# A change to a kernel

A Trainium2 kernel in raw Bass. Each change is traced through the code before it is run; then its result is given, and at the end why.

## The inputs

From the reference program:

~~~python
D_MODEL = 2048
BATCH = 1
SEQ = 256
DEPTH = 1
BLOCK = 128
N_BRANCH = 4
BRANCH_W = D_MODEL // 4
A_HEADS = 4
A_HD = BRANCH_W // (2 * A_HEADS)
B_WIDTH = BRANCH_W
B_BLOCKS = 8
B_CONV = 4
B_C = 8.0
C_HEADS = 4
C_HD = BRANCH_W // C_HEADS
D_HEADS = 8
D_KV = 2
D_GROUP = D_HEADS // D_KV
D_HD = BRANCH_W // D_HEADS
WINDOW = 128
D_FF = -(-8 * D_MODEL // (3 * 256)) * 256
IN_SIZES = (
    2 * A_HEADS * A_HD, 2 * A_HEADS * A_HD, 2 * A_HEADS * A_HD,
    B_WIDTH, B_WIDTH,
    C_HEADS * C_HD, C_HEADS * C_HD, C_HEADS * C_HD, C_HEADS,
    D_HEADS * D_HD, D_KV * D_HD, D_KV * D_HD,
    N_BRANCH * D_MODEL,
)
IN_COLS = sum(IN_SIZES)
RMS_EPS = 1e-6
NEG_INF = -1e30
BLK = 128
EPS = 1e-6
NEG = -1e30
TINY = 1e-30
FORCE = 1e4
A_DILATIONS = (1, 4, 16)
A_WINDOWS = (128, 512, 2048)
A_GROUPS = 3
A_HD_2 = 128
B_HEADS = 16
B_KV = 2
B_REP = B_HEADS // B_KV
B_HD = 64
CMP_LEN = 32
CMP_STRIDE = 16
CMP_HIDDEN = 128
SLC_LEN = 64
N_SEL = 16
WIN = 512
N_BRANCH_2 = 2
def setup_inputs(seed=0):
    out = dict(first_inputs(seed))
    for name, value in second_inputs(seed + 1).items():
        if name != "x":
            out[name + "_2"] = value
    return out
def setup_inputs(seed=0):
    import zlib
    import numpy as np
    out = dict(_drawn_inputs(seed))
    spreads = {}
    factors = {'b_gate': 5.916,
     'diff_lk1': 2.735,
     'diff_lq2': 2.823,
     'diff_subln': 3.683,
     'lru_ba': 8.0,
     'lru_bx': 8.0,
     'swa_sinks': 8.0,
     'norm_ffn': 2.813,
     'norm_mix_2': 6.435,
     'pe_cmp_k_2': 8.0,
     'norm_x_2': 8.0,
     'norm_mem_2': 8.0,
     'norm_ffn_2': 34.68,
     'norm_final_2': 32.313}
    for name, (base, spread) in spreads.items():
        noise = np.random.default_rng([zlib.crc32(name.encode()), seed]).standard_normal(out[name].shape)
        drawn = base * np.exp(spread * noise) if base else spread * noise
        out[name] = jnp.asarray(drawn.astype(out[name].dtype))
    for name, factor in factors.items():
        out[name] = (out[name] * factor).astype(out[name].dtype)
    return out
~~~

## The kernel

This version passes the check below. Parts that the changes do not touch are left out, as marked.

~~~python
from contextlib import ExitStack, contextmanager
from collections import defaultdict
import math
import numpy as np
import concourse.bass as bass
from concourse import mybir
F32 = mybir.dt.float32
BF16 = mybir.dt.bfloat16
F32R = mybir.dt.float32r
I32 = mybir.dt.int32
U32 = mybir.dt.uint32
ALU = mybir.AluOpType
ACT = mybir.ActivationFunctionType
AX = mybir.AxisListType
P = 128
D = 2048
T = 256
KC = D // P
# ... lines 19 to 21 left out
EPS = 1e-6
LAM_INIT = 0.8 - 0.6 * math.exp(-0.0)
RING = 4
HW = D // 2
BRANCHES = 4
N_KEYS = 128
TOPK = 16
# ... lines 29 to 45 left out
def weight_stream():
    full = D
    s = []
    def rows(name, tensor, at, n):
# ... lines 50 to 64 left out
    s.append(("ffn", FT // 2, [(w, k, 2, full) for k in range(2) for w in ("w_ffn_gate", "w_ffn_up")]))
    rows("down", "w_ffn_down", 0, FT)
    s.append(("dil", 1, [("w_in_2", b + 4 * g + h, 0, full) for h in range(4) for g in range(3) for b in (V2, Q2, K2)]))
    def gate2(n, j):
        return ("w_in_2", GATES2 + KC * n + j, 0, full)
    up_a = [("w_up_2", (4 * a, 4, 0, 512), 0, full) for a in range(4)]
    up_b = [("w_up_2", (2 * u, 2, 512, 1536), 0, full) for u in range(8)]
    s.append(("nsa_kv", 1, [("w_in_2", BKV2 + k, 0, full) for k in (0, 1, 3, 2, 5, 4)] + [gate2(0, j) for j in range(4)]))
    s.append(("nsa", 1, [x for p in range(8) for x in [("w_in_2", BQ2 + p, 0, full)] +
              ([gate2(0, 4 + 3 * p + t) for t in range(3)] if p < 4 else
# ... lines 75 to 82 stand in the diff
        e = half * HALF
        s.append((f"u{half}", HALF // 8, [("expert_u_2", e + k, 8, full) for k in range(8)]))
        rows(f"v{half}", "expert_v_2", e, HALF)
    return s
class Counts:
    def __init__(self, engine, sems, found):
# ... lines 89 to 92 left out
    def at(self, key, more=0):
        v = self.n[key] + more
        per = self.per.get(key, 0)
        return v if self.turn is None or not per else self.turn * per + v
    def up(self, key):
        self.n[key] += 1
        self.last = key
        return self.sems[key], 1
    def next(self, key, unit=1):
        self.n["got " + key] += 1
        v = self.at("got " + key)
        return self.sems[key], v * unit
    def own(self):
        return self.sems[self.last], self.at(self.last)
# ... lines 107 to 128 left out
def hold(eng, sem, value):
    if not isinstance(value, int) or value > 0:
        eng.wait_ge(sem, value)
LOOP_COUNTS = {
# ... lines 133 to 155 left out
    "DVE v1": {"lo": 8, "got land0": 1, "got land1": 1, "got land2": 1, "got land3": 1, "xkl_ready": 4, "got xkh_ready": 4},
}
def build(nc, dram, out):
    found = {}
    stream = weight_stream()
    names = [s[0] for s in stream]
    ctx = ExitStack()
    with ctx:
        S = {}
# ... lines 165 to 171 stand in the diff
            sem(*[f"{what}_{e}{b}" for what in ("full", "free") for e in "av"])
        sem("act", "dve", "pool")
        sem("xh_ready", "xl_ready", "sq_ready", "tmp_ready", "h_ready", "src_ready", "rs_var", "rs_std")
        sem("scored", "exped", "normed", "gate_ready", "gate_free", "conv_ready", "small_hi", "small_lo")
        sem("lru_exp", "lru_m", "lru_s", "lsm_a", "lsm_b", "lsm_c", "cum_ready")
        sem("a_ms", "a_sd", "a_y", "cmp_in", "cmp_hid", "cmp_s", "kv_ready")
        sem("top_m", "top_e", "idx_ready", "lr_ready", "er_ready", "oh_ready", "g1_staged", "g1_out0", "g1_out1", "g1_in0", "g1_in1", "gbuf_free", "w1_free", "lam_a", "lam_b", "masks_free", "out_ready", "y_ready", "xkh_ready", "xkl_ready", "kv2_ready")
        sem("spread", "a_ready")
# ... lines 180 to 185 left out
        ps = ctx.enter_context(nc.psum_tensor("ps", [P, 8, 512], F32))
        hT = sb("hT", [P, KC, T])
# ... lines 188 to 190 left out
        xh, xl = x2[:, :, 0, :], x2[:, :, 1, :]
        raw = sb("raw", [P, RING, D])
        wh = sb("wh", [P, 4, HW], F32R)
        wl = sb("wl", [P, 4, HW], F32R)
        par = sb("par", [P, N_PARAMS])
        ident = sb("ident", [P, P])
        ones = sb("ones", [P, P])
# ... lines 198 to 205 left out
        rstd = sb("rstd", [P, T])
        small = sb("small", [P, 64])
        nmax = sb("nmax", [P, 8])
        ssum = sb("ssum", [P, 8])
        rinv = sb("rinv", [P, 8])
        arena0 = nc.sbuf_base + (192 - nc.sbuf_base) % 256
        arena_bytes = (nc.sbuf_usable_end - arena0) // 64 * 64 - 64
        def at(name, kb, shape, dt=F32):
            size = int(np.prod(shape[1:])) * (2 if dt == BF16 else 4)
            assert kb * 1024 + size <= arena_bytes, (name, kb, size, arena_bytes)
            return nc.alloc_sbuf_tensor_at(name, shape, dt, offset=arena0 + int(kb * 1024))
        y2 = at("y2", 0, [P, 16, 2, T], F32R)
        yh, yl = y2[:, :, 0, :], y2[:, :, 1, :]
        tmp = at("tmp", 32, [P, KC, T])
# ... lines 220 to 227 left out
        pr = at("pr", 32, [P, 4, 2, T])
        pt = at("pt", 40, [P, 4, 512])
        qs = at("qs", 48, [P, 3, T])
# ... lines 231 to 237 left out
        vt = at("vt", 80, [P, T])
# ... lines 239 to 261 left out
        f_h = at("f_h", 81, [P, 4 * KC], F32R)
        f_l = at("f_l", 81.25, [P, 4 * KC], F32R)
        mix2 = at("mix2", 66, [P, KC, T])
        gt_b = at("gt_b", 24, [P, 8, T])
        gt_c = at("gt_c", 50, [P, 4, T])
# ... lines 267 to 273 stand in the diff
        ag = at("ag", 0, [P, HALF, T])
        e1t = rstd
        e2t = at("e2t", 64, [P, T])
        g_t = at("g_t", 65, [P, T])
        oh_l = at("oh_l", 66, [P, 2, 4, P])
# ... lines 279 to 300 left out
        def p_col(name, j=0, n=1):
            o, w = PARAMS[name]
            return par[:, o + j:o + j + n]
# ... lines 304 to 310 left out
        def reg(b):
            return ps[:, b, 0:T]
# ... lines 313 to 320 left out
        def _(sp):
# ... lines 322 to 329 left out
            def send(chunk, turn, ordinal, slot):
                tensor, first, step, width = chunk
                if not isinstance(ordinal, int) or ordinal >= RING:
                    sp.wait_ge(S["hi"], 2 * ordinal - 2 * RING + 2)
                    sp.wait_ge(S["lo"], 2 * ordinal - 2 * RING + 2)
                src = dram[tensor]
                if isinstance(first, tuple):
                    t0, n, c0, c1 = first
                    src = src[t0:t0 + n, :, c0:c1].rearrange("t p w -> p t w")
                    sp.dma_start(raw[:, slot, :].rearrange("p (t w) -> p t w", t=n), src).then_inc(S[f"land{slot}"], 16)
                    return
                idx = first + (step * turn if step else 0)
                src = src[idx] if isinstance(idx, int) else src[bass.ds(idx, 1)].rearrange("o p w -> (o p) w")
                sp.dma_start(raw[:, slot, 0:width], src).then_inc(S[f"land{slot}"], 16)
# ... lines 344 to 355 left out
            sp.dma_start(out, tmp[:]).then_inc(S["out_done"], 16)
            sp.wait_ge(S["out_done"], 16)
        @block.tensor
        def _(pe):
            k = Counts("PE", S, found)
            mm = nc.tensor.matmul
            fresh = []
            def reserve(*banks):
                for b in banks:
                    for e in "av":
                        key = f"full_{e}{b}"
                        if k.held.get(key, 0) != k.n[key]:
                            hold(pe, S[f"free_{e}{b}"], k.at(key))
                            k.held[key] = k.n[key]
            def unit():
                pe.wait_ge(S["hi"], k.at("begun", 1))
                pe.wait_ge(S["lo"], k.at("begun", 1))
                return k.n["begun"] % 4
            def high():
                pe.wait_ge(S["hi"], k.at("begun", 1))
                return k.n["begun"] % 4
            def low():
                pe.wait_ge(S["lo"], k.at("begun"))
            def begin(ins, first):
                if first:
                    ins.then_inc(*k.up("begun"))
# ... lines 382 to 388 stand in the diff
                    j = high()
# ... lines 390 to 404 stand in the diff
                m.then_inc(*k.up(f"full_a{b}"))
            def parts_T(parts):
                kc = 0
                for b, y0, nk in parts:
                    reserve(b)
                    o = reg(b)
                    for n in range(nk):
                        if kc % 8 == 0:
# ... lines 413 to 418 left out
                    m.then_inc(*k.up(f"full_v{b}"))
# ... lines 420 to 426 left out
            def rows(first, last):
                x = k.n["got xkl_ready"] % 2
                pe.wait_ge(*k.next("xkl_ready"))
                for t0 in range(0, KC, 8):
                    j = high()
                    for t in range(t0, t0 + 8):
                        o = ps[:, t // 2, (t % 2) * T:(t % 2 + 1) * T]
                        c = slice(t % 8 * P, (t % 8 + 1) * P)
                        begin(mm(o, wh[:, j, c], xkh[:, x, :], start=first and t % 2 == 0, stop=False,
                                 skip_group_check=True), t % 8 == 0)
                        mm(o, wh[:, j, c], xkl[:, x, :], start=False, stop=False, skip_group_check=True)
                    low()
                    for t in range(t0, t0 + 8):
                        o = ps[:, t // 2, (t % 2) * T:(t % 2 + 1) * T]
                        c = slice(t % 8 * P, (t % 8 + 1) * P)
                        m = mm(o, wl[:, j, c], xkh[:, x, :], start=False, stop=last,
                               skip_group_check=True)
                        if last and t % 2 == 1:
                            m.then_inc(*k.up(f"full_v{t // 2}"))
            def residual(name, n):
                reserve(*range(8))
                rows(True, False)
                rows(False, False)
                if n > 4:
                    with k.loop(name, pe, n // 4 - 1):
                        for _ in range(4):
# ... lines 453 to 465 stand in the diff
                reserve(b)
                pe.wait_ge(*k.next("small_lo"))
                for kc in range(KC):
                    c, o = slice(kc * width, (kc + 1) * width), ps[0:width, b, 0:T]
                    mm(o, wh_s[:, c], xh[:, kc, :], start=kc == 0, stop=False)
                    mm(o, wh_s[:, c], xl[:, kc, :], start=False, stop=False)
                    m = mm(o, wl_s[:, c], xh[:, kc, :], start=False, stop=kc == KC - 1)
                m.then_inc(*k.up(f"full_a{b}"))
            def small_turn(b, width, reader):
# ... lines 475 to 478 left out
                m.then_inc(*k.up(f"full_{reader}{b}"))
            def staged(*banks):
                reserve(*banks)
            def qk(b, q, key, lo=0, hi=P, more=None):
                reserve(b)
                for i in range(2):
                    o = ps[:, b, i * T:(i + 1) * T]
                    m = mm(o, q[lo:hi, i * P:(i + 1) * P], key[lo:hi, :], start=True, stop=more is None)
                    if more is not None:
                        m = more(o)
                m.then_inc(*k.up(f"full_v{b}"))
            BLOCKS = ((0, 0), (1, 0), (1, 1), (0, 1))
            def turn_probs(maps, n_blocks=3):
                for m in maps:
                    reserve(2 + m)
                    for n, (i, kt) in enumerate(BLOCKS[:n_blocks]):
                        ins = nc.tensor.transpose(ps[:, 2 + m, n * P:(n + 1) * P],
                                                  pr[:, m, i, kt * P:(kt + 1) * P], ident[:])
                    ins.then_inc(*k.up(f"full_a{2 + m}"))
# ... lines 498 to 500 left out
            pe.wait_ge(S["table_ready"], 1)
            sum_squares()
            normed_x()
            for ct in range(4):
# ... lines 505 to 507 left out
                if ct == 0:
                    pe.wait_ge(S["gates_in"], 16)
# ... lines 510 to 679 left out
            def nsa_values(g):
                reserve(6)
                for hh in range(2):
# ... lines 683 to 685 left out
                    m = mm(o, vcd[0:C_CMP, g, :], ptc[0:C_CMP, hh, :], start=False, stop=True,
                           skip_group_check=True)
                m.then_inc(*k.up("full_v6"))
            for pair in range(8):
# ... lines 690 to 698 left out
                for hh in range(2):
# ... lines 700 to 702 left out
                    m.then_inc(*k.up(f"full_v{6 + hh}"))
# ... lines 704 to 723 left out
            def fill_up(u):
                parts_T([(b, 4, 8) for b in UP_BANKS[u % 2]])
                marks["up_b", u] = k.n[f"full_v{UP_BANKS[u % 2][1]}"]
            pe.wait_ge(S["y_ready"], 28)
            k.n["got y_ready"] = 28
            fill_up(0)
            fill_up(1)
            tile_T(1)
            tile_T(0)
# ... lines 733 to 766 stand in the diff
            pe.wait_ge(S["keys_in"], 16)
            def keys_of(h):
                reserve(2)
                for i in range(2):
                    for side in range(2):
                        c = (2 * i + side) * P
                        m = mm(ps[:, 2, c:c + P], qt[:, h % 2, side, i * P:(i + 1) * P], keysT[:, side, :],
# ... lines 774 to 776 left out
            def route(n):
# ... lines 778 to 785 left out
                m.then_inc(*k.up(f"full_v{b}"))
# ... lines 787 to 792 left out
            for c in range(HALF):
# ... lines 794 to 797 left out
                if c == ROUTE_ROW - 2:
                    pe.wait_ge(*k.next("idx_ready"))
                    for n, src in enumerate((etab[:, :, 0, :], etab[:, :, 1, :], wts[:])):
# ... lines 801 to 803 left out
                        m.then_inc(*k.up(f"full_v{3 + n}"))
# ... lines 805 to 814 left out
        def _(act):
            k = Counts("ACT", S, found)
            f = nc.scalar.activation
            def own():
                act.wait_ge(*k.own())
            def take(b):
                act.wait_ge(S[f"full_a{b}"], k.at(f"free_a{b}", 1))
            def flag(key):
                own()
                f(small[:, 60:61], ones[:, 0:1], ACT.Copy).then_inc(*k.up(key))
            def half(free=False, width=HW):
                u = k.n["hi"]
                ring = u // 2 % RING
                if u % 2 == 0:
                    act.wait_ge(*k.next(f"land{ring}", 16))
                if not free and u >= 4:
                    hold(act, S["begun"], k.at("hi", -2))
                c = u % 2 * HW
                f(wh[:, u % 4, 0:width], raw[:, ring, c:c + width], ACT.Copy).then_inc(*k.up("hi"))
            def split(free=False, width=HW):
                half()
                half(free, width)
            def done(b, meanwhile=None):
                half()
                if meanwhile is not None:
                    meanwhile()
                take(b)
                half(True)
            def gate(n, j, meanwhile=None):
                b = 0 if j % 2 else 1
                done(b, meanwhile)
                f(gt1[:, j % 8, :], reg(b), ACT.Sigmoid, bias=p_col("b_gate", KC * n + j)).then_inc(*k.up(f"free_a{b}"))
                if j % 4 == 3:
                    flag("gate_ready")
            def mixed_in(n, q, meanwhile=None):
                half()
                if meanwhile is not None:
                    meanwhile()
                act.wait_ge(S["full_v3"], marks["wb", n, q])
                half(True)
            def done_v(b, count):
                half()
                act.wait_ge(S[f"full_v{b}"], count)
                half(True)
            def xsplit(src, n, begun):
# ... lines 860 to 870 stand in the diff
                            xsplit(src, i * 4 + (2 + j), k.at("hi", -3))
                for j in range(2):
                    split()
                    xsplit(src, n - 2 + j, k.at("hi", -3))
                if more:
                    split()
            def norm(src, arrived=None, parts=True):
                for q in range(4):
                    c = slice(4 * q, 4 * q + 4)
                    if arrived is None:
                        act.wait_ge(*k.next("h_ready"))
                    elif q < len(arrived):
                        act.wait_ge(*arrived[q])
                    f(tmp[:, c, :], src[:, c, :], ACT.Square).then_inc(*k.up("sq_ready"))
                act.wait_ge(*k.next("rs_var"))
                f(rstd[:], rstd[:], ACT.Sqrt).then_inc(*k.up("rs_std"))
                if parts:
                    for q in range(4):
                        c = slice(4 * q, 4 * q + 4)
                        act.wait_ge(*k.next("tmp_ready"))
                        f(xh[:, c, :], tmp[:, c, :], ACT.Copy).then_inc(*k.up("xh_ready"))
            def evac(b, dst, scale=None):
                take(b)
                src = ps[:, b, 0:T]
                if scale is None:
                    f(dst, src, ACT.Copy).then_inc(*k.up(f"free_a{b}"))
                else:
                    f(dst, src, ACT.Copy, scale=scale).then_inc(*k.up(f"free_a{b}"))
            def flat(t):
                return t.rearrange("p a b -> p (a b)")
            def exps(maps, joint=False):
                for m in maps:
                    for i in range(2):
                        bias = nmax[:, i:i + 1] if joint else nmax[:, 2 * m + i:2 * m + i + 1]
                        ins = f(pr[:, m, i, :], pr[:, m, i, :], ACT.Exp, bias=bias,
                                accum_out=ssum[:, 2 * m + i:2 * m + i + 1])
                        last = m == maps[-1] and i == 1
                        ins.then_inc(*k.up("exped" if last else "act"))
            def probs_out(maps, n_blocks=3):
                for m in maps:
                    take(2 + m)
                    w = n_blocks * P
                    f(pt[:, m, 0:w], ps[:, 2 + m, 0:w], ACT.Copy).then_inc(*k.up(f"free_a{2 + m}"))
            act.wait_ge(S["params_in"], 16)
            act.wait_ge(S["table_ready"], 1)
# ... lines 916 to 1088 left out
            def nsa_out():
                probs_out([0, 1, 2, 3])
                take(7)
                f(flat(ptc[0:C_CMP, :, :]), ps[0:C_CMP, 7, :], ACT.Copy).then_inc(*k.up("free_a7"))
            def first_exps():
                act.wait_ge(*k.next("scored"))
                f(sc[:, :, :, 0:C_CMP], sc[:, :, :, 0:C_CMP], ACT.Exp).then_inc(*k.up("act"))
                for m in range(2):
                    for i in range(2):
                        f(pr[:, m, i, :], pr[:, m, i, :], ACT.Exp, bias=nmax[:, 2 * m + i:2 * m + i + 1],
                          accum_out=ssum[:, 2 * m + i:2 * m + i + 1]).then_inc(*k.up("act"))
# ... lines 1100 to 1131 left out
            def up_done(u):
                done_v(UP_BANKS[u % 2][1], marks["up_b", u])
            for u in range(2):
                up_done(u)
            act.wait_ge(*k.next("gate_free"))
            for j in (12, 13):
                done(1 - j % 2)
# ... lines 1139 to 1170 stand in the diff
            def keys_out(h):
                take(2)
                f(svs[:, h, :], ps[:, 2, :], ACT.Copy).then_inc(*k.up("free_a2"))
            for h in range(8):
                for side in range(2):
                    done(side)
                    evac(side, qt[:, h % 2, side])
                if h:
                    keys_out(h - 1)
            def weigh_hots(n):
                act.wait_ge(*k.next("er_ready"))
                for s in range(4):
                    o = oh_g[:, n % 2, s, :]
                    f(o, o, ACT.Copy, scale=g_t[:, 4 * n + s:4 * n + s + 1]).then_inc(*k.up("act" if s < 3 else "lr_ready"))
            def stage_out(n):
# ... lines 1186 to 1188 left out
                act.wait_ge(S[f"free_v{b}"], marks["route", n])
# ... lines 1190 to 1236 left out
        def _(dve):
            k = Counts("DVE", S, found)
            v = nc.vector
            def own():
                dve.wait_ge(*k.own())
            def take(b):
                dve.wait_ge(S[f"full_v{b}"], k.at(f"free_v{b}", 1))
            def flag(key):
                own()
                v.memset(small[:, 63:64], 0.0).then_inc(*k.up(key))
            def step(ins):
                ins.then_inc(*k.up("dve"))
                own()
            def half(width=HW):
                u = k.n["lo"]
                ring = u // 2 % RING
                if u % 2 == 0:
                    dve.wait_ge(*k.next(f"land{ring}", 16))
                dve.wait_ge(S["hi"], k.at("lo", 1))
                c = u % 2 * HW
                v.tensor_tensor(wl[:, u % 4, 0:width], raw[:, ring, c:c + width], wh[:, u % 4, 0:width].bitcast(F32),
                                ALU.subtract).then_inc(*k.up("lo"))
            def split(width=HW):
                half()
                half(width)
            def xsplit(src, n):
                x = k.n["xkl_ready"] % 2
# ... lines 1264 to 1274 stand in the diff
                            xsplit(src, i * 4 + (2 + j))
                for j in range(2):
                    split()
                    xsplit(src, n - 2 + j)
                if more:
                    split()
                for b in range(8):
                    take(b)
                    h = hT[:, 2 * b:2 * b + 2, :]
                    v.tensor_tensor(h, h, ps[:, b, :].rearrange("p (a t) -> p a t", a=2),
                                    ALU.add).then_inc(*k.up(f"free_v{b}"))
                    if b % 2:
                        flag("h_ready")
            def norm(src, gain, dst=None):
                take(0)
                v.tensor_scalar(rstd[:], ps[:, 0, 0:T], 1.0 / D, EPS, ALU.mult, ALU.add)\
                    .then_inc(*k.up("free_v0"))
                flag("rs_var")
                dve.wait_ge(*k.next("rs_std"))
                step(v.reciprocal(rstd[:], rstd[:]))
                def lower(q):
                    c = slice(4 * q, 4 * q + 4)
                    dve.wait_ge(*k.next("xh_ready"))
                    v.tensor_tensor(xl[:, c, :], tmp[:, c, :], xh[:, c, :].bitcast(F32),
                                    ALU.subtract).then_inc(*k.up("xl_ready"))
                for q in range(4):
                    for kc in range(4 * q, 4 * q + 4):
                        o = tmp if dst is None else dst
                        v.scalar_tensor_tensor(o[:, kc, :], src[:, kc, :], p_col(gain, kc), rstd[:],
                                               ALU.mult, ALU.mult).then_inc(*k.up("dve"))
                    if dst is None:
                        flag("tmp_ready")
                        if q:
                            lower(q - 1)
                    elif dst is src:
                        flag("h_ready")
                if dst is None:
                    lower(3)
            def slope(i):
                return p_col("slopes", i) if isinstance(i, int) else p_dyn("slopes", i)
            def score(m, mask, slope_col):
                take(2 + m)
                v.scalar_tensor_tensor(pr[:, m], mask, slope_col, ps[:, 2 + m, :].rearrange("p (i s) -> p i s", i=2),
                                       ALU.mult, ALU.add).then_inc(*k.up(f"free_v{2 + m}"))
            def bring_max(n, key="scored"):
                own()
                v.tensor_reduce(nmax[:, 0:2 * n], pr[:, 0:n].rearrange("p m i s -> p (m i) s"), AX.X, ALU.max,
                                negate=True).then_inc(*k.up(key))
            def normalise(n, key="normed"):
                rows = pr[:, 0:n].rearrange("p m i s -> p (m i) s")
                v.tensor_tensor(rows, rows, rinv[:, 0:2 * n].unsqueeze(2).to_broadcast([P, 2 * n, T]),
                                ALU.mult).then_inc(*k.up(key))
            def take_y(b, n, lo=0):
                take(b)
                src = ps[:, b, 0:T]
# ... lines 1330 to 1408 left out
                v.tensor_copy(ysb[:], ps[:, 6, 0:T].rearrange("p (i e) -> p i e", i=2)).then_inc(*k.up("free_v6"))
# ... lines 1410 to 1430 left out
                v.tensor_tensor(pr[:, 0], pr[:, 0], pr[:, 1], ALU.add).then_inc(*k.up("normed"))
# ... lines 1432 to 1483 left out
                    v.tensor_copy(cumq[:, 0:8], ps[:, 7, 0:8]).then_inc(*k.up("free_v7"))
# ... lines 1485 to 1542 left out
            for h in range(4):
# ... lines 1544 to 1551 left out
                v.tensor_reduce(nmax[:, 0:2], pr[:, 0:3].rearrange("p m i s -> p i m s"), AX.XY, ALU.max,
                                negate=True).then_inc(*k.up("scored"))
# ... lines 1554 to 1561 left out
            def blocks_in(kv, pe_name):
                for h in range(2):
                    r = slice(64 * h, 64 * h + 64)
                    src = kcx[r, kv].rearrange("p g (c b) -> p b g c", b=16)
# ... lines 1566 to 1635 left out
            def mixed_a(a):
                dve.wait_ge(*k.next("gate_ready"))
                for t in range(4):
                    b, m = 2 + t, mix2[:, 4 * a + t, :]
                    take(b)
                    v.tensor_tensor(m, reg(b), m, ALU.mult).then_inc(*k.up(f"free_v{b}"))
            def mixed_b(u):
                dve.wait_ge(*k.next("gate_ready"))
                for t, b in enumerate(UP_BANKS[u % 2]):
                    j = 2 * u + t
                    take(b)
                    v.tensor_tensor(mtmp[:], reg(b), gate_b(j), ALU.mult).then_inc(*k.up(f"free_v{b}"))
                    own()
                    step(v.tensor_tensor(mix2[:, j, :], mix2[:, j, :], mtmp[:], ALU.add))
            for pair in range(8):
# ... lines 1651 to 1655 left out
                half()
                nsa_probs(pair)
                half()
                half()
                if pair >= 4:
                    mixed_a(pair - 4)
                half()
            split()
# ... lines 1664 to 1669 stand in the diff
                mixed_b(u)
            flag("gate_free")
            split()
            split()
            split()
# ... lines 1675 to 1706 stand in the diff
            def own_then_max():
                own()
                v.memset(small[:, 62:63], 0.0).then_inc(*k.up("dve"))
            def first8(rows, vals, n):
                own_then_max()
                for r in range(n):
                    v.max(vals[:, r, 0:8], rows[:, r, :]).then_inc(*k.up("dve"))
                own()
            def without8(rows, scratch, vals, idx, n):
                own_then_max()
                for r in range(n):
                    v.max_index(idx[:, r, 0:8], vals[:, r, 0:8], rows[:, r, :]).then_inc(*k.up("dve"))
                    v.match_replace(scratch[:, r, :], vals[:, r, 0:8], rows[:, r, :], -3e38).then_inc(*k.up("dve"))
# ... lines 1720 to 1734 left out
            def search(part, h):
# ... lines 1736 to 1750 left out
                elif part == 5:
                    next8(cand2, ctop, cidx, 2)
                    v.tensor_tensor(wts[:, :, h * TOPK:(h + 1) * TOPK], ctop[:],
                                    ctop[:, :, 0:1].to_broadcast([P, 2, TOPK]), ALU.subtract).then_inc(*k.up("dve"))
# ... lines 1755 to 1791 left out
            for c in range(ROUTE_ROW):
# ... lines 1793 to 1797 left out
                elif c == ROUTE_ROW - 3:
                    dve.wait_ge(*k.next("top_e"))
                    for i in range(2):
                        row = wts[:, i, :].rearrange("p (h s) -> p h s", s=TOPK)
# ... lines 1802 to 1848 left out
        def _(pool):
# ... lines 1850 to 1857 left out
            g.memset(ones[:], 1.0).then_inc(*k.up("pool"))
# ... lines 1859 to 1878 left out
            g.memset(rstd[:, 0:1], 0.0).then_inc(S["table_ready"], 1)
# ... lines 1880 to 1882 left out
                       allow_small_or_imprecise_dtypes=True).then_inc(*k.up("pool"))
                select(nd2[:, j], NEG, 0, [[P, 2], [-1, T]], 1)
            select(nd2[:, 0], NEG, P, [[-P, 2], [1, T]], -1)
            pool.wait_ge(*k.own())
            g.iota(dist_i[:], [[P, 2], [-1, T]], base=0, channel_multiplier=1).then_inc(S["table_ready"], 1)
# ... lines 1888 to 1898 stand in the diff
            for turn in range(2):
                pool.wait_ge(S[f"g1_out{turn}"], 16 * 8)
            for r in range(8):
                pool.wait_ge(S["gbuf_free"], r + 1)
                g.dma_start(gbuf[:, r % 2], g1[:, :, P * r:P * r + P].rearrange("k p w -> p k w")).then_inc(S[f"g1_in{r % 2}"], 16)
# ... lines 1904 to 1910 left out
def layout(x):
# ... lines 1912 to 1927 left out
        "w_xq_2": _tiles(x["w_xq_2"][0]),
        "w_xkv_2": _tiles(x["w_xkv_2"][0]),
# ... lines 1930 to 1949 left out
    def row(v):
# ... lines 1951 to 1955 left out
    parts = {
# ... lines 1957 to 1970 left out
def kernel(**inputs):
# ... lines 1972 to 1975 left out
    dram = {name[3:]: nc.dram_tensor(name, a.shape, F32, kind="ExternalInput").ap() for name, a in arrays.items()}
# ... lines 1977 to 1981 left out
~~~

## The check

Each version is built for the chip and then run in the instruction-level simulator with its race detector on. The run must end, and the outputs must be finite and agree with the reference within bounds. A version can fail by a data race, a semaphore race, a deadlock, NaN or inf, wrong values, a read of memory that it has not written, or a refusal by the build. The simulator fills memory that was never written with NaN and refuses most reads of bytes that still belong to an earlier tile. The race detector takes semaphore waits and drains, with what follows from them, as order. Queue order serves between TensorE's matmuls and transposes, except in the row-tile case below; on another engine it does not order a compute instruction's write after an earlier compute instruction's read, whatever the distance. It also counts as data races, when nothing orders them, two engines on one PSUM bank and 32-partition quadrant, reads included; two matmuls from different row tiles of one tiling mode into one bank and quadrant; and two Pool instructions in which different Q7 cores both read or both write the same 16 partitions, the cores being counted from each operand's start partition. A wait on an engine's compute instruction covers its earlier compute instructions. Most reads of SBUF or PSUM bytes last written under another tensor's name are refused, padding included.

## Change 1, to the kernel above

~~~diff
--- before.py
+++ after.py
@@ -75,8 +75,8 @@
                [gate2(1, 2 * p - 8), gate2(1, 2 * p - 7), up_a[p - 4]])] + [gate2(1, j) for j in range(8, 12)]))
     s.append(("mix2", 1, up_b[0:2] + [gate2(1, 12), gate2(1, 13)] + up_b[2:3] + [gate2(1, 14), gate2(1, 15)] + up_b[3:8]))
     rows("out2", "w_out_2", 0, KC)
-    s.append(("mem_kv", 1, [("w_xkv_2", b + k, 0, full) for k in range(4) for b in (4, 0)]))
-    s.append(("cross", 1, [("w_xq_2", k, 0, full) for k in range(4)]))
+    s.append(("mem_kv", 1, [("w_xkv_2", k, 0, full) for k in (0, 1, 2, 3, 4, 5)]))
+    s.append(("cross", 1, [("w_xq_2", k, 0, full) for k in range(4)] + [("w_xkv_2", k, 0, full) for k in (6, 7)]))
     rows("xo", "w_xo_2", 0, 4)
     s.append(("pq", 4, [("w_pq_2", k, 4, full) for k in range(4)]))
     for half in range(2):
@@ -165,7 +165,7 @@
         def sem(*keys):
             for key in keys:
                 S[key] = ctx.enter_context(nc.semaphore(key))
-        sem("params_in", "x_in0", "x_in1", "x_in2", "x_in3", "mem_in", "gates_in", "small_in", "keys_in", "mem_normed", "wk_in", "wv_in", "out_done", "table_ready")
+        sem("params_in", "x_in0", "x_in1", "x_in2", "x_in3", "mem_in", "gates_in", "small_in", "keys_in", "mem_free", "wk_in", "wv_in", "out_done", "table_ready")
         sem(*[f"land{s}" for s in range(RING)])
         sem("hi", "lo", "begun")
         for b in range(8):
@@ -267,7 +267,10 @@
         mtmp = at("mtmp", 56, [P, T])
         hidT = at("hidT", 0, [P, FT, T])
         gt2 = at("gt2", 48, [P, 2, T])
-        memT = at("memT", 0, [P, KC, T])
+        memT = at("memT", 32, [P, KC, T])
+        sq_m = [at("sq_m0", 0, [P, 8, T]), at("sq_m1", 58, [P, 8, T])]
+        qx = at("qx", 48, [P, 4, T])
+        vt2 = at("vt2", 81, [P, T])
         kx = at("kx", 56, [P, 4, T])
         vx = at("vx", 60, [P, 4, 2, P])
         yx = at("yx", 64, [P, 4, T])
@@ -382,7 +385,7 @@
             def quarter(kc):
                 if fresh and kc % 4 == 0:
                     pe.wait_ge(*fresh[kc // 4])
-            def tile_T(b, reader="a"):
+            def tile_T(b, reader="a", x_h=xh, x_l=xl):
                 reserve(b)
                 o = reg(b)
                 for kc0 in range(0, KC, 8):
@@ -390,15 +393,15 @@
                     for kc in range(kc0, kc0 + 8):
                         quarter(kc)
                         c = slice(kc % 8 * P, (kc % 8 + 1) * P)
-                        begin(mm(o, wh[:, j, c], xh[:, kc, :], start=kc == 0, stop=False), kc % 8 == 0)
-                        mm(o, wh[:, j, c], xl[:, kc, :], start=False, stop=False)
+                        begin(mm(o, wh[:, j, c], x_h[:, kc, :], start=kc == 0, stop=False), kc % 8 == 0)
+                        mm(o, wh[:, j, c], x_l[:, kc, :], start=False, stop=False)
                     low()
                     for kc in range(kc0, kc0 + 8):
                         c = slice(kc % 8 * P, (kc % 8 + 1) * P)
-                        m = mm(o, wl[:, j, c], xh[:, kc, :], start=False, stop=kc == KC - 1)
+                        m = mm(o, wl[:, j, c], x_h[:, kc, :], start=False, stop=kc == KC - 1)
                 m.then_inc(*k.up(f"full_{reader}{b}"))
                 fresh.clear()
-            def turn_V(taken, b):
+            def turn_V(taken, b, vt=vt):
                 reserve(taken, b)
                 for i in range(2):
                     m = nc.tensor.transpose(ps[:, b, i * P:(i + 1) * P], vt[:, i * P:(i + 1) * P], ident[:])
@@ -453,13 +456,13 @@
                             rows(False, False)
                 rows(False, False)
                 rows(False, True)
-            def sum_squares():
-                reserve(0)
+            def sum_squares(b=0, parts=(tmp[:, 0:8], tmp[:, 8:16])):
+                reserve(b)
                 for q in range(4):
                     pe.wait_ge(*k.next("sq_ready"))
                     for kc in range(4 * q, 4 * q + 4):
-                        m = mm(ps[:, 0, 0:T], ones[:], tmp[:, kc, :], start=kc == 0, stop=kc == KC - 1)
-                m.then_inc(*k.up("full_v0"))
+                        m = mm(reg(b), ones[:], parts[kc // 8][:, kc % 8, :], start=kc == 0, stop=kc == KC - 1)
+                m.then_inc(*k.up(f"full_v{b}"))
             def normed_x():
                 fresh.extend([k.next("xl_ready") for q in range(4)])
             def small_mm(b, width, wh_s, wl_s):
@@ -733,34 +736,53 @@
             fill_up(2)
             tile_T(1)
             tile_T(0)
-            for u in range(3, 8):
+            fill_up(3)
+            sum_squares(7, [t[:] for t in sq_m])
+            for u in range(4, 8):
                 fill_up(u)
             residual("out2", KC)
-            sum_squares()
             normed_x()
-            for h in range(4):
-                tile_T(0)
-                tile_T(1)
-                turn_V(0, 2)
-            sum_squares()
+            tile_T(0)
+            tile_T(1)
+            sum_squares(7)
+            tile_T(0)
+            tile_T(1)
+            tile_T(0)
+            tile_T(1)
+            turn_V(0, 7)
             normed_x()
-            def cross_finish(h):
-                pe.wait_ge(*k.next("normed"))
-                turn_probs([0], 4)
-                staged(2)
+            tile_T(0, "a", yh, yl)
+            turn_V(1, 7, vt2)
+            tile_T(1, "a", yh, yl)
+            def cross_scores(pair):
+                for h in (2 * pair, 2 * pair + 1):
+                    qk(2 + h, qx[:, h], kx[:, h])
+            def cross_values(pair):
+                staged(2 + 2 * pair, 3 + 2 * pair, 7, 2)
                 reserve(6)
-                o = ps[:, 6, 0:T]
-                mm(o, vx[:, h, 0, :], pt[:, 0, 0:T], start=True, stop=False, skip_group_check=True)
-                mm(o[:, P:T], vx[:, h, 1, :], pt[:, 0, T:T + P], start=False, stop=False, skip_group_check=True)
-                mm(o[:, 0:P], vx[:, h, 1, :], pt[:, 0, T + P:2 * T], start=False, stop=True,
-                   skip_group_check=True).then_inc(*k.up("full_v6"))
-            for h in range(4):
-                tile_T(h % 2)
-                if h:
-                    cross_finish(h - 1)
-                staged(0, 1)
-                qk(2, qs[:, 0], kx[:, h])
-            cross_finish(3)
+                for n in range(2):
+                    h, o = 2 * pair + n, ps[:, 6, n * T:(n + 1) * T]
+                    mm(o, vx[:, h, 0, :], pt[:, h, 0:T], start=True, stop=False, skip_group_check=True)
+                    mm(o[:, P:T], vx[:, h, 1, :], pt[:, h, T:T + P], start=False, stop=False, skip_group_check=True)
+                    m = mm(o[:, 0:P], vx[:, h, 1, :], pt[:, h, T + P:2 * T], start=False, stop=True,
+                           skip_group_check=True)
+                m.then_inc(*k.up("full_v6"))
+            staged(0, 1)
+            cross_scores(0)
+            tile_T(0, "a", yh, yl)
+            tile_T(1, "a", yh, yl)
+            pe.wait_ge(*k.next("normed"))
+            turn_probs([0, 1], 4)
+            cross_values(0)
+            staged(0, 1)
+            cross_scores(1)
+            tile_T(0)
+            tile_T(1)
+            turn_V(0, 7)
+            pe.wait_ge(*k.next("normed"))
+            turn_probs([2, 3], 4)
+            turn_V(1, 2, vt2)
+            cross_values(1)
             residual("xo", 4)
             sum_squares()
             normed_x()
@@ -860,11 +882,16 @@
                 x = k.n["xkh_ready"] % 2
                 hold(act, S["begun"], begun)
                 f(xkh[:, x, :], dyn(src, n), ACT.Copy).then_inc(*k.up("xkh_ready"))
-            def residual(src, name, n, more=True):
+            def residual(src, name, n, more=True, between=None):
                 act.wait_ge(*k.next("src_ready"))
                 for j in range(2):
                     xsplit(src, j, k.at("hi", -4))
-                if n > 4:
+                if between is not None:
+                    for j in range(n - 4):
+                        split()
+                        xsplit(src, 2 + j, k.at("hi", -3))
+                        between(j)
+                elif n > 4:
                     with k.loop(name, act, n // 4 - 1) as i:
                         for j in range(4):
                             split()
@@ -1139,32 +1166,73 @@
                 gate_of(gate_b(j), 1 - j % 2)
             flag("gate_ready")
             up_done(2)
+            def squared(q, src, dst):
+                f(dst[:, 4 * (q % 2):4 * (q % 2) + 4, :], src[:, 4 * q:4 * q + 4, :], ACT.Square).then_inc(*k.up("sq_ready"))
+            def deviation():
+                act.wait_ge(*k.next("rs_var"))
+                f(rstd[:], rstd[:], ACT.Sqrt).then_inc(*k.up("rs_std"))
+            def high_part(q, dst):
+                c = slice(4 * q, 4 * q + 4)
+                act.wait_ge(*k.next("tmp_ready"))
+                f(dst[:, c, :], tmp[:, c, :], ACT.Copy).then_inc(*k.up("xh_ready"))
             for j in (14, 15):
                 done(1 - j % 2)
                 gate_of(gate_b(j), 1 - j % 2)
+                if j == 14:
+                    act.wait_ge(S["mem_in"], 16)
+                for q in (2 * j - 28, 2 * j - 27):
+                    squared(q, memT, sq_m[q // 2])
             flag("gate_ready")
-            for u in range(3, 8):
+            up_done(3)
+            deviation()
+            for u in range(4, 8):
                 up_done(u)
-            residual(mix2, "out2", KC)
+            def memory_high(row):
+                if row in (1, 3, 5, 7):
+                    high_part(row // 2, xh)
+            residual(mix2, "out2", KC, between=memory_high)
             for q in range(4):
                 act.wait_ge(*k.next("h_ready"))
-            norm(memT, [(S["mem_in"], 16)])
+                squared(q, hT, tmp[:, 8 * (q // 2):8 * (q // 2) + 8, :])
             split(True)
-            for h in range(4):
-                done(0)
-                evac(0, vt[:])
-                done(1)
-                evac(1, kx[:, h])
-                evac(2, flat(vx[:, h]))
-            norm(hT, [k.next("mem_normed")])
-            for h in range(4):
-                done(h % 2)
-                evac(h % 2, qs[:, 0], 128.0 ** -0.5)
-                if h:
-                    probs_out([0], 4)
+            def head_exps(h):
                 act.wait_ge(*k.next("scored"))
-                exps([0])
-            probs_out([0], 4)
+                exps([h, h + 1])
+            done(0)
+            evac(0, kx[:, 0])
+            done(1)
+            evac(1, kx[:, 1])
+            deviation()
+            done(0)
+            evac(0, kx[:, 2])
+            done(1)
+            evac(1, kx[:, 3])
+            high_part(0, yh)
+            done(0)
+            evac(0, vt[:])
+            high_part(1, yh)
+            done(1)
+            evac(1, vt2[:])
+            high_part(2, yh)
+            evac(7, flat(vx[:, 0]))
+            high_part(3, yh)
+            done(0)
+            evac(0, qx[:, 0], 128.0 ** -0.5)
+            evac(7, flat(vx[:, 1]))
+            done(1)
+            evac(1, qx[:, 1], 128.0 ** -0.5)
+            done(0, lambda: head_exps(0))
+            evac(0, qx[:, 2], 128.0 ** -0.5)
+            done(1)
+            evac(1, qx[:, 3], 128.0 ** -0.5)
+            probs_out([0, 1], 4)
+            done(0, lambda: head_exps(2))
+            evac(0, vt[:])
+            done(1)
+            evac(1, vt2[:])
+            evac(7, flat(vx[:, 2]))
+            probs_out([2, 3], 4)
+            evac(2, flat(vx[:, 3]))
             residual(yx, "xo", 4)
             norm(hT)
             split(True)
@@ -1264,11 +1332,16 @@
                 dve.wait_ge(*k.next("xkh_ready"))
                 v.tensor_tensor(xkl[:, x, :], dyn(src, n), xkh[:, x, :].bitcast(F32),
                                 ALU.subtract).then_inc(*k.up("xkl_ready"))
-            def residual(src, name, n, more=True):
+            def residual(src, name, n, more=True, between=None):
                 flag("src_ready")
                 for j in range(2):
                     xsplit(src, j)
-                if n > 4:
+                if between is not None:
+                    for j in range(n - 4):
+                        split()
+                        xsplit(src, 2 + j)
+                        between(j)
+                elif n > 4:
                     with k.loop(name, dve, n // 4 - 1) as i:
                         for j in range(4):
                             split()
@@ -1664,6 +1737,7 @@
             split()
             split()
             take_y(6, 11)
+            flag("mem_free")
             split()
             for u in range(2):
                 split()
@@ -1675,32 +1749,85 @@
             mixed_b(2)
             split()
             split()
+            def variance():
+                take(7)
+                v.tensor_scalar(rstd[:], ps[:, 7, 0:T], 1.0 / D, EPS, ALU.mult, ALU.add).then_inc(*k.up("free_v7"))
+                flag("rs_var")
+            def inverse():
+                dve.wait_ge(*k.next("rs_std"))
+                step(v.reciprocal(rstd[:], rstd[:]))
+            def scaled(q, src, gain):
+                for kc in range(4 * q, 4 * q + 4):
+                    v.scalar_tensor_tensor(tmp[:, kc, :], src[:, kc, :], p_col(gain, kc), rstd[:],
+                                           ALU.mult, ALU.mult).then_inc(*k.up("dve"))
+                flag("tmp_ready")
+            def low_part(q, hi, lo):
+                c = slice(4 * q, 4 * q + 4)
+                dve.wait_ge(*k.next("xh_ready"))
+                v.tensor_tensor(lo[:, c, :], tmp[:, c, :], hi[:, c, :].bitcast(F32),
+                                ALU.subtract).then_inc(*k.up("xl_ready"))
             for u in range(3, 8):
+                if u == 4:
+                    variance()
                 split()
                 mixed_b(u)
-            flag("w1_free")
-            residual(mix2, "out2", KC)
-            norm(memT, "norm_mem_2")
-            split()
-            for h in range(4):
-                split()
-                split()
-            flag("mem_normed")
-            norm(hT, "norm_x_2")
-            for h in range(4):
-                split()
-                if h:
-                    take(6)
-                    v.tensor_copy(yx[:, h - 1, :], ps[:, 6, 0:T]).then_inc(*k.up("free_v6"))
-                take(2)
-                v.tensor_copy(pr[:, 0], ps[:, 2, :].rearrange("p (i s) -> p i s", i=2)).then_inc(*k.up("free_v2"))
-                bring_max(1)
+                if u == 5:
+                    inverse()
+                if u >= 5:
+                    scaled(u - 5, memT, "norm_mem_2")
+            def memory_low(row):
+                if row == 0:
+                    scaled(3, memT, "norm_mem_2")
+                elif row in (2, 4, 6, 8):
+                    low_part(row // 2 - 1, xh, xl)
+            residual(mix2, "out2", KC, between=memory_low)
+            split()
+            split()
+            variance()
+            split()
+            inverse()
+            scaled(0, hT, "norm_x_2")
+            split()
+            scaled(1, hT, "norm_x_2")
+            low_part(0, yh, yl)
+            split()
+            scaled(2, hT, "norm_x_2")
+            low_part(1, yh, yl)
+            scaled(3, hT, "norm_x_2")
+            split()
+            low_part(2, yh, yl)
+            low_part(3, yh, yl)
+            split()
+            split()
+            split()
+            def cross_scored(pair):
+                for m in (2 * pair, 2 * pair + 1):
+                    take(2 + m)
+                    v.tensor_copy(pr[:, m], ps[:, 2 + m, :].rearrange("p (i s) -> p i s", i=2)).then_inc(*k.up(f"free_v{2 + m}"))
+                own()
+                v.tensor_reduce(nmax[:, 4 * pair:4 * pair + 4], pr[:, 2 * pair:2 * pair + 2].rearrange("p m i s -> p (m i) s"),
+                                AX.X, ALU.max, negate=True).then_inc(*k.up("scored"))
+            def cross_normed(pair):
+                c = slice(4 * pair, 4 * pair + 4)
                 dve.wait_ge(*k.next("exped"))
-                step(v.reciprocal(rinv[:, 0:2], ssum[:, 0:2]))
-                normalise(1)
-                own()
-            take(6)
-            v.tensor_copy(yx[:, 3, :], ps[:, 6, 0:T]).then_inc(*k.up("free_v6"))
+                step(v.reciprocal(rinv[:, c], ssum[:, c]))
+                rows = pr[:, 2 * pair:2 * pair + 2].rearrange("p m i s -> p (m i) s")
+                v.tensor_tensor(rows, rows, rinv[:, c].unsqueeze(2).to_broadcast([P, 4, T]), ALU.mult).then_inc(*k.up("normed"))
+            def cross_out(pair):
+                take(6)
+                v.tensor_copy(yx[:, 2 * pair:2 * pair + 2, :], ps[:, 6, :].rearrange("p (h t) -> p h t", h=2)).then_inc(*k.up("free_v6"))
+            cross_scored(0)
+            half()
+            cross_normed(0)
+            half()
+            split()
+            cross_out(0)
+            cross_scored(1)
+            half()
+            cross_normed(1)
+            half()
+            split()
+            cross_out(1)
             residual(yx, "xo", 4)
             norm(hT, "norm_ffn_2")
             split()
@@ -1888,11 +2015,11 @@
             loads = [("dil", 1, small_w[:], dram["w_bgate"], "small_in"), ("dil", 1, w2[:], dram["w_cmp2"], "small_in")]
             loads += [("dil", 1, w1[kv][64 * h:64 * h + 64], dram["w_cmp1"][kv][64 * h:64 * h + 64, 16 * h:16 * h + 16, :],
                        "wv_in" if kv else "wk_in") for kv in range(2) for h in range(2)]
-            loads += [("mem", 2, memT[:], dram["mem"], "mem_in")]
             for phase, free, dst, src, landed in loads:
-                if free:
-                    pool.wait_ge(S["w1_free"], free)
+                pool.wait_ge(S["w1_free"], free)
                 g.dma_start(dst, src).then_inc(S[landed], 16)
+            pool.wait_ge(S["mem_free"], 1)
+            g.dma_start(memT[:], dram["mem"]).then_inc(S["mem_in"], 16)
             for turn in range(16):
                 pool.wait_ge(S["g1_staged"], turn + 1)
                 g.dma_start(g1[turn], stage[:, turn % 2].rearrange("p e t -> p (e t)")).then_inc(S[f"g1_out{turn % 2}"], 16)
~~~

### Trace

1. The hunks, in order.
   - Stream: `mem_kv` becomes xkv 0..5, and `cross` becomes xq 0..3 plus xkv 6, 7.
   - Semaphore `mem_normed` becomes `mem_free`.
   - `memT` moves to 32 KiB. New buffers are `sq_m0` (0..8), `sq_m1` (58..66), `qx` (48..52) and `vt2` (81..82).
   - PE: `tile_T` and `turn_V` take operands, and `sum_squares` takes a bank and parts. The mix2, mem and cross sequences are rewritten over banks 0..7.
   - ACT and DVE: `residual` gains `between`. The memory norm moves into mix2/out2, the x norm goes to `yh`/`yl`, and heads go in pairs.
   - Pool: the memory load waits for `mem_free`.

2. Stream order. PE consumes K0 K1 K2 K3 V0 V1, then q0 q1 q2 q3, then V2 V3, which matches the list. ACT has one `split(True)` and twelve `done` calls: kx 4, V0/V1 2, qx 4, V2/V3 2. The old count was 8 + 4. On DVE there are nine splits before `cross_scored(0)`, then two for each of the two pairs, 13 in all. The old code had 1 + 8 + 4 = 13. The counts agree.

3. `memT` at 32..48 lies over `pr` (32..40), `pt` (40..48) and `tmp` (32..48). Can the DMA land over live NSA data? Pool waits `mem_free`, flagged after `take_y(6, 11)`. That take follows the PE matmuls of `nsa_values`, which increment `full_v6` and are the last printed readers of the probability tiles. `flag` begins with `own()`. The DMA is ordered after them.

4. `memT` against `tmp`. `scaled` reads `memT[:, kc]` and writes `tmp[:, kc]` on the same bytes, each kc once, so no memT byte is read after tmp wrote it. ACT's square reads come earlier: `sq_ready`, PE, `full_v7`, then DVE's `variance`. DVE has no wait on `mem_in`, but ACT has `act.wait_ge(S["mem_in"], 16)` before `squared`, and that chain reaches DVE. Closed.

5. `sq_m0` lies over y tiles 0..3 (2 KiB each). `fill_up` uses `(b, 4, 8)`, y tiles 4..11 at bytes 8..24 KiB, and `gt_b` is 24..32. The readers of y 0..3 are the `up_a` tiles, finished on PE before gate 14, whose `done` ACT has passed. `sq_m1` ends at 66, where `mix2` starts, and `mtmp` is 56..57. Earlier occupants of 58..66 are in left-out lines. Any NSA use by DVE precedes `mem_free` and so `mem_in`. With j = 14, q = 0, 1; with j = 15, q = 2, 3. All four quarters are written before PE's reads.

6. Memory norm progress. PE runs `fill_up(3)`, `sum_squares(7, ...)`, `fill_up(4)`. ACT runs `up_done(3)`, then `deviation`. DVE at u = 3 splits the chunk that `up_done(3)` finishes, multiplies, and at u = 4 runs `variance` before any split. `rs_var` therefore needs no later ACT work. `inverse` at u = 5 finds `rs_std`. Removing the second `w1_free` flag is matched by Pool now waiting only for 1.

7. out2 unrolled. `between` runs j = 0..11 with sources 2..13, then 14 and 15; the old loop ran 3 turns of 4. PE keeps its loop, with its own counts. ACT high parts are at rows 1, 3, 5, 7; DVE runs `scaled(3)` at row 0 and low parts at rows 2, 4, 6, 8. ACT row 7 needs the fourth `tmp_ready`, given at DVE row 0; DVE row 8 needs ACT row 7. No cycle. Writing `xh` needs the gate tiles done: ACT took banks 0 and 1 for j = 14, 15. Whether `xkh` shares storage with `x2`, and whether `Counts` insists on every `LOOP_COUNTS` entry, is left out.

8. hT norm into `tmp`. ACT overwrites `tmp` after its own `high_part(3)` read and DVE's `low_part(3)` read. Queue order would not order that write after the read. ACT's `xh_ready` goes to DVE, then a later DVE `h_ready`, and ACT waits `h_ready` before squaring. Ordered. The second `variance` overwrites `rstd` after its last readers, which `flag("tmp_ready")` with `own()` had waited for.

9. Progress, tiles 0..11 being K0..V3.
   - PE tile 1 needs chunk 1, which both splitters give. `sum_squares(7)` follows; ACT finishes chunk 3 before `deviation`, DVE splits chunk 3, then `inverse`.
   - ACT tiles 2, 3 need low chunks 2, 3, already done, then `high_part(0)` finds `scaled(0)`.
   - DVE `low_part(0)` waits on it after chunk 4. `low_part(1)` needs `high_part(1)`, after tile 4, whose low chunk 4 is done. `scaled(3)` precedes chunk 6. `high_part(2)` follows tile 5, and `evac(7)` needs only `turn_V(0, 7)`.
   - Tile 6 waits four `xl_ready`, the last from `low_part(3)`, already reachable. Splits 7, 8, 9 follow ACT's.

10. Pair 0. ACT's `half()` of chunk 10 (u = 20, `begun` 18) needs the second half of tile 8 begun. PE issues scores then tile 8, with no need of `normed`. Then `head_exps(0)` needs `scored`, given after chunk 9. DVE `half` has chunk 10a, `cross_normed` gets `exped`, 10b comes after tile 8, and chunk 11 after tile 9. Pair 1 repeats with chunks 12, 13 and tiles 10, 11. No deadlock.

11. Operands under reuse. `vt` is rewritten for V2 after `evac(7)` of V0, and `vt2` for V3 after that of V1; `vt2` lies on mix2 tile 15, read out before out2 ended. `staged(0, 1)` covers `qx` and the earlier `kx`. `cross_values(0)` stages 2, 3, 7, and `cross_values(1)` stages 4, 5, 7, 2, the bank of V3's transpose. The queries use `yh`/`yl`, so memory in `xh`/`xl` survives for V2 and V3.

12. Does `pr` overwrite live `tmp`? `take(2)` before the copy follows `qk`, which follows tile 6, which waited the last `xl_ready`; the high reads precede it. Closed. `pt` (40..48) is later still.

13. Bank 6 holds two heads. Head 1's start clears the bank's bits, not data, as the Trainium skill's PSUM page states. Head 0's three matmuls are complete by then, so nothing adds to it afterwards. Blocks (0,0),(1,0),(1,1),(0,1) match the slices `0:T`, `T:T+P`, `T+P:2T`. Softmax columns are `4*pair` to `4*pair+3`, the same as ACT's `2*m+i`.

14. Bank sharing. Each PE write to 2..7 has `reserve` of both readers' counters, and `evac`/`take` read after `full`. `yx` (64..68) is written long after `sq_m1` and `mix2` died. The new operands keep the engine and dtype forms legal: ACT and DVE handle PSUM, and DMA touches SBUF only.

15. Weighing. No fault appears in the printed lines. The riskiest access is `tmp` written in place over `memT`, closed by one read per kc and by the `mem_in` to `sq_ready` to `full_v7` chain. The residue is the left-out placement of buffers near 58..66, the storage of `xkh`, and the loop-count check. The forecast is a pass.

Verdict before the run: it passes the check (chance of passing: 79 in 100).

### Result

The version passed the check. It also gave the right result on a Trainium2 chip.

## Why change 1 passed

A near version deadlocked:

~~~text
DeadlockException: Deadlock detected!
simulate(): machine quiescent with 10 timeline(s) still parked — deadlock:
  Core 0: DVE waits for ACT, ACT waits for DVE.
  The program has branches, so an instruction said to be still to come may never run.
  Core 0: DVE is stuck at I-29921 (TensorTensor, kernel.py:1325): hi (Sem118) is 716 and must be >= 717. ACT I-25093 (Activation, kernel.py:855) would add 1, but comes 2 instructions after I-25090, where ACT is stuck; 275 more instructions would add to it.
[cut]
~~~

From that version to this one:

~~~diff
--- before.py
+++ after.py
@@ -1768,7 +1768,7 @@
                                 ALU.subtract).then_inc(*k.up("xl_ready"))
             for u in range(3, 8):
-                split()
                 if u == 4:
                     variance()
+                split()
                 mixed_b(u)
                 if u == 5:
~~~

The change puts the memory norm inside the mix2 loop, where both splitters work in lockstep. ACT runs `up_done(3)`, then `deviation()`, whose first line is `act.wait_ge(*k.next("rs_var"))`, and only then `up_done(4)`, whose first `half()` raises `hi` for the next chunk. DVE's `half` waits for that `hi`, and here only `variance()` raises `rs_var`. So DVE must reach `variance()` before its split of u = 4, and the passing order does: `if u == 4: variance()` stands before `split()`.

PE issues `sum_squares(7, ...)` straight after `fill_up(3)`, so bank 7 fills without that chunk.

The near version calls `split()` first. DVE then needs `hi` at 717 and finds 716. The message says the ACT instruction that would add it comes 2 instructions after the one where ACT is stuck. That one is likely the wait for `rs_var` or the Sqrt behind it, since the message does not name ACT's semaphore. DVE waits for ACT's next `half`, and ACT waits for DVE's `variance()`. The rule comes from the code's waits, and the message confirms the pair.

The trace in hindsight. The forecast was right. Step 6 decided it: it put `variance` "before any split" of u = 4 and concluded that `rs_var` needs no later ACT work, which is the property the near version lacks. The counts recompute: nine splits before `cross_scored(0)`, 13 in all, rows 0 to 11 in out2, and `begun` 18 for u = 20. Steps 3, 5 and 7 rested partly on left-out lines: other occupants of the 58 to 66 KiB range, the storage of `xkh`, and the check against `LOOP_COUNTS`. The pass settles these for the simulator, and the chip gave the right result in its own run.

To carry over. When a norm's cross-engine handshake is moved into a loop where one engine's split waits for the other's, check at each handshake whose producer is the engine that waits in its split that this producer reaches it before any split whose counterpart the consumer issues only after its wait.
